# A change to a kernel

A Trainium2 kernel in Tile for eight cores. Each change is traced through the code before it is run; then its result is given, and at the end why.

## The inputs

From the reference program:

~~~python
D_MODEL = 1024
BATCH = 1
SEQ = 4096
DEPTH = 1
HEAD_DIM = 64
MIX_WIDTH = D_MODEL
ATTN_WIDTH = MIX_WIDTH // 2
ATTN_Q_HEADS = ATTN_WIDTH // HEAD_DIM
ATTN_KV_HEADS = 2
KV_WIDTH = ATTN_KV_HEADS * HEAD_DIM
WINDOW = 128
ATTN_BLOCK = 128
RWKV_WIDTH = MIX_WIDTH // 4
RWKV_HEADS = RWKV_WIDTH // HEAD_DIM
DECAY_LORA = 64
ICLR_LORA = 64
RWKV_LN_EPS = 64e-5
GLA_VAL_WIDTH = MIX_WIDTH // 4
GLA_HEADS = 4
GLA_VAL_DIM = GLA_VAL_WIDTH // GLA_HEADS
GLA_KEY_WIDTH = GLA_VAL_WIDTH // 2
GLA_KEY_DIM = GLA_KEY_WIDTH // GLA_HEADS
GLA_GATE_LORA = 16
GLA_GATE_NORMALIZER = 16.0
GLA_CHUNK = 64
IN_SPLITS = (ATTN_WIDTH, KV_WIDTH, KV_WIDTH, ATTN_WIDTH,
             3 * RWKV_WIDTH, RWKV_WIDTH,
             GLA_KEY_WIDTH, GLA_KEY_WIDTH, GLA_VAL_WIDTH, GLA_VAL_WIDTH)
IN_WIDTH = 2 * ATTN_WIDTH + 2 * KV_WIDTH + 4 * RWKV_WIDTH + 2 * GLA_KEY_WIDTH + 2 * GLA_VAL_WIDTH
NORM_EPS = 1e-6
kernel_name = "hybrid_swa_rwkv7_gla_parallel_heads"
~~~

The reference program's inputs, by name, type and shape, before any split over the cores:

~~~text
x: bfloat16 [1, 4096, 1024]
c: bfloat16 [1, 1024]
ada_w: bfloat16 [1, 1024, 3072]
ada_b: bfloat16 [1, 3072]
norm_pre: bfloat16 [1, 1024]
norm_post: bfloat16 [1, 1024]
w_in: bfloat16 [1, 1024, 3072]
w_out: bfloat16 [1, 1024, 1024]
attn_sinks: bfloat16 [1, 8]
rwkv_mu_rkv: bfloat16 [1, 768]
rwkv_mu_w: bfloat16 [1, 1024]
rwkv_mu_a: bfloat16 [1, 1024]
rwkv_w0: bfloat16 [1, 256]
rwkv_w1: bfloat16 [1, 1024, 64]
rwkv_w2: bfloat16 [1, 64, 256]
rwkv_a0: bfloat16 [1, 256]
rwkv_a1: bfloat16 [1, 1024, 64]
rwkv_a2: bfloat16 [1, 64, 256]
rwkv_k_k: bfloat16 [1, 256]
rwkv_k_a: bfloat16 [1, 256]
rwkv_r_k: bfloat16 [1, 4, 64]
rwkv_ln_w: bfloat16 [1, 256]
rwkv_ln_b: bfloat16 [1, 256]
gla_gk1: bfloat16 [1, 1024, 16]
gla_gk2: bfloat16 [1, 16, 128]
gla_gk_b: bfloat16 [1, 128]
gla_norm_w: bfloat16 [1, 64]
~~~

## The kernel

This version passes the check below. Parts that the changes do not touch are left out, as marked.

~~~python
import numpy as np
import ml_dtypes
from concourse import mybir, bass
from concourse.libnrt import (
    PhysicalAddress,
    get_dma_mask_from_physical,
    logical_to_physical_core_id,
)
BF = mybir.dt.bfloat16
F32 = mybir.dt.float32
U16 = mybir.dt.uint16
A = mybir.AluOpType
AF = mybir.ActivationFunctionType
AX = mybir.AxisListType
GROUPS = [list(range(8))]
ALL = ("core_a", "core_b", "hbm")
NP_BF = ml_dtypes.bfloat16
def input_shard_spec():
    return {"ada_w": (None, None, ALL), "ada_b": (None, ALL)}
def _constants():
    t = np.arange(128)
    ident = np.eye(128)
# ... lines 23 to 72 left out
def _per_core():
    tab = np.zeros((8, 128, 12), np.float32)
    for c in range(8):
        tab[c, :, 0] = 1.0 if c > 0 else 0.0
        for j in range(1, 8):
            tab[c, :, j] = 1.0 if j == c else 0.0
    return tab
def kernel(tc, ins, outs, dbg=None):
# ... lines 81 to 92 left out
    V, S, P, PE = nc.vector, nc.scalar, nc.gpsimd, nc.tensor
# ... lines 94 to 98 left out
    ):
        S.preload_act_table_set("natural_log_exp_and_others")
        rot = [0]
        def bank(tag):
            if tag == "pB":
                rot[0] ^= 1
                tag = f"t{rot[0]}"
            return gr.tile([128, 512], F32, name=tag, tag=tag, bufs=2 if tag == "pA" else 1)
        def pair(p):
            if p == 2:
                return bank("t0"), bank("t1")
            if p == 3:
                return bank("pA"), bank("pA")
            return bank(f"w{p}a"), bank(f"w{p}b")
        def after(later, earlier):
            tc.add_manual_dep(later.ins, earlier.ins.name, mybir.DependencyInfo(mybir.DependencyClass.NoSync, mybir.DependencyReason.DATA), reason="table order")
# ... lines 115 to 118 left out
        def sb(shape, dt, name, pool=ap):
            return pool.tile(shape, dt, name=name, tag=share.get(name, name))
# ... lines 121 to 125 left out
        def C(name):
            o, n = offs[name]
            return cst[:, o : o + n]
        arena = sb([128, 29696], BF, "arena", wp)
        W = {}
# ... lines 131 to 134 left out
        def win(k, col, n):
            for (lo, hi), t in W.items():
                if lo <= col and col + n <= hi:
                    return t[:, k, col - lo : col - lo + n]
# ... lines 139 to 141 left out
        TK = w_out_f[:, 0:4096].rearrange("p (a i n) -> p a i n", a=2, i=4)
        X = w_out_f[:, 4096:6144].rearrange("p (a i e n) -> p a i e n", a=2, i=4, e=2)
        GS = arena[:, 24576:28672].rearrange("p (a i n) -> p a i n", a=2, i=4)
# ... lines 145 to 183 left out
        def load_w(lo, hi, eng):
            for (a, b), t in W.items():
                if a <= lo and hi <= b:
                    return eng.dma_start(out=t[:, :, lo - a : hi - a], in_=w_src[:, :, lo:hi])
# ... lines 188 to 193 left out
        Z = sb([128, 2, 8, 4, 64], BF, "Z")
# ... lines 195 to 226 left out
        Q = nc.sync
        gate_dma = Q.dma_start(out=gk1[:], in_=ins["gla_gk1"][0].rearrange("(k p) n -> p k n", p=128))
        tc.add_manual_dep(gate_dma.ins, mine_inst.ins.name, mybir.DependencyInfo(mybir.DependencyClass.Sync, mybir.DependencyReason.DATA), reason="weights behind the broadcast")
        def load(*a_, **k_):
            d = Q.dma_start(*a_, **k_)
            after(d, gate_dma)
# ... lines 233 to 258 left out
        def par(nm, j=0):
            o, n = rb[nm]
            return pvb[:, o + j : o + j + 1]
        def parn(nm):
            o, n = rb[nm]
            return pvb[:, o : o + n]
# ... lines 265 to 325 left out
        def project(col, n=128, rhs_lo=128, rhs_n=512):
            ps = bank("pA")
            for k in range(8):
                PE.matmul(ps[0:n, 0:rhs_n], win(k, col, n), hT[:, k, rhs_lo : rhs_lo + rhs_n], start=k == 0, stop=k == 7)
            return ps
        lastnle = []
        tanhs = []
        def tanh(o, i_, **kw):
            t = S.activation(o, i_, AF.Tanh, **kw)
            for l_ in lastnle:
                after(t, l_)
            tanhs.append(t)
        def shift_mix(j, o):
            col = 1280 + 128 * j
            ps = project(col)
            hp = bank("w1a")
            for k in range(8):
                PE.matmul(hp[:, 0:1], win(k, col, 128), hT[:, k, 127:128], start=k == 0, stop=k == 7)
            t1 = wk.tile([128, 514], BF, name="t1", tag="t1")
            mu = par("rwkv_mu_rkv", j)
            S.activation(t1[:, 2:514], ps[:], AF.Copy, scale=mu)
            S.activation(t1[:, 1:2], hp[:, 0:1], AF.Copy, scale=mu)
            V.scalar_tensor_tensor(o, ps[:], omu[:, j : j + 1], t1[:, 1:513], A.mult, A.add)
            return o
# ... lines 350 to 359 left out
        def key(p):
# ... lines 361 to 363 left out
            sq = wk.tile([128, 512], BF, name="sq", tag="bA", bufs=3)
            P.tensor_tensor(sq[:], kraw[p], kraw[p], A.mult)
            ps = bank("w1b")
            PE.matmul(ps[:], blk2[:, p, :], sq[:], start=True, stop=True)
            ssk = wk.tile([128, 512], F32, name="ssk", tag="fA")
# ... lines 369 to 371 left out
            rn = wk.tile([128, 512], F32, name="rn", tag="fB")
# ... lines 373 to 390 left out
        rr, vv, rt, at, bt, kt, bonus = [], [], [], [], [], [], []
        def project_rv(p):
            rv.append((shift_mix(0 + p, rrk[:, p, :]), shift_mix(4 + p, sb([128, 512], BF, f"vv{p}")[:])))
        rv = []
        lws = []
        for p in range(2):
            ps = bank("pB")
            PE.matmul(ps[:], w2a[:, 0, 128 * p : 128 * p + 128], lmid[:], start=True, stop=True)
            lw = wk.tile([128, 512], F32, name="lw", tag="fA")
# ... lines 400 to 408 left out
        def prepare(p):
            lw = lws[p]
            bcum = wk.tile([128, 512], F32, name="bcum", tag="fB")
# ... lines 412 to 419 left out
            def chunks(ap_):
                return ap_.rearrange("p (c t) -> p c t", t=64)
# ... lines 422 to 429 left out
            am = wk.tile([128, 512], BF, name="am", tag="bB", bufs=3)
# ... lines 431 to 434 left out
            km = wk.tile([128, 512], BF, name="km", tag="bC", bufs=3)
# ... lines 436 to 439 left out
            rkk = wk.tile([128, 512], BF, name="rkk", tag="rkk")
# ... lines 441 to 448 left out
        def add_bonus(p, rkk):
            ps = bank("pA")
            PE.matmul(ps[:], hblk[:, p, :], rkk[:], start=True, stop=True)
            bo = sb([128, 512], BF, f"bonus{p}")
            V.tensor_mul(bo[:], ps[:], vv[p])
            bonus.append(bo)
        QT = sb([128, 2, 8, 64], BF, "QT")
        MT = sb([128, 2, 8, 128], BF, "MT")
        P.memset(MT[:], 0.0)
        Yl = sb([128, 2, 8, 64], BF, "Yl")
        def chunk_phase(p):
# ... lines 460 to 467 left out
            UA = wk.tile([128, 4, 2, 2, 64], BF, name="UA", tag=f"UA{p}", bufs=1)
            Tt = wk.tile([128, 4, 2, 64], BF, name="Tt", tag=f"Tt{p}", bufs=1)
            AkV = wk.tile([128, 4, 2, 64], BF, name="AkV", tag=f"AkV{p}", bufs=1)
            def tview(t):
                return t[:].rearrange("p (i e t) -> p i e t", i=4, e=2)
# ... lines 473 to 520 left out
            for c in range(2):
                qm, dy = (b_[:].rearrange("p (i n) -> p i n", i=4) for b_ in pair(p))
                sl = slice(64 * c, 64 * c + 64)
                for i in range(4):
                    for e in range(2):
                        es = slice(64 * e, 64 * e + 64)
                        W_ = X[sl, p, i, e, 0:64]
# ... lines 528 to 563 left out
        gab = wk.tile([128, 512], F32, name="gab", tag="fA")
# ... lines 565 to 573 left out
        gd = wk.tile([128, 512], F32, name="gd", tag="fB")[:].rearrange("p (i t) -> p i t", t=128)
        V.tensor_tensor(gd, gb4, gb4[:, :, 63:64].to_broadcast([128, 4, 128]), A.subtract)
        V.tensor_scalar(gd, gd, 80.0, -80.0, A.min, A.max)
        gep = wk.tile([128, 512], BF, name="gep", tag="t1")
        gem = wk.tile([128, 512], BF, name="gem", tag="t1")
# ... lines 579 to 598 left out
        def q_proj(g):
            ps = project(128 * g)
            for e in range(2):
                S.activation(q_aug[0:64, 2 * g + e, :], ps[64 * e : 64 * e + 64, :], AF.Copy, scale=0.125)
# ... lines 603 to 664 left out
        def exchange(dst, src):
            with tc.collective(replica_groups=GROUPS, shared_outs=[dst], sems=1) as cc:
                inc = cc.remote_dma_broadcast_einops(dst, src[:], remote_sem=cc.sems[0], repeat="R p f -> S p R f")
                cc.wait_inc(cc.sems[0], inc, acquire=[dst])
# ... lines 669 to 672 left out
        def texp(*a_, **k_):
            t = S.activation(*a_, **k_)
            after(t, table[0])
            exps.append(t)
        def attend(i, g, cur, prv):
            for h4 in range(4):
                lq = q_aug[:, 4 * g + h4, 128 * i : 128 * i + 128]
                hs_ = slice(128 * h4, 128 * h4 + 128)
                PE.matmul(prv[:, hs_], lq, k_aug[:, g, 128 * i : 128 * i + 128], start=True, stop=True)
                PE.matmul(cur[:, hs_], lq, k_aug[:, g, 128 * i + 128 : 128 * i + 256], start=True, stop=True)
            V.copy_predicated(cur[:].rearrange("p (h t) -> p h t", h=4), prevm[:].unsqueeze(1).to_broadcast([128, 4, 128]), prv[:].rearrange("p (h t) -> p h t", h=4))
            nm = wk.tile([128, 4], F32, name="nm", tag="nm", bufs=4)
            V.tensor_reduce(nm[:], cur[:].rearrange("p (h t) -> p h t", h=4), AX.X, A.max)
            skg = sinks[:, 4 * g : 4 * g + 4]
            V.scalar_tensor_tensor(nm[:], nm[:], -1.0, nsinks[:, 4 * g : 4 * g + 4], A.mult, A.min)
            es_ = wk.tile([128, 4], F32, name="es", tag="es", bufs=4)
            V.tensor_tensor(es_[:], skg, nm[:], A.add)
            texp(es_[:], es_[:], AF.Exp)
            rs = wk.tile([128, 4], F32, name="rs", tag="rs", bufs=4)
            Pm = wk.tile([128, 512], BF, name="Pm", tag="bA", bufs=3)[:].rearrange("p (h t) -> p h t", h=4)
            for h4 in range(4):
                hs_ = slice(128 * h4, 128 * h4 + 128)
                texp(Pm[:, h4, :], cur[:, hs_], AF.Exp, bias=nm[:, h4 : h4 + 1], accum_out=rs[:, h4 : h4 + 1])
            def rest():
                V.tensor_tensor(rs[:], rs[:], es_[:], A.add)
                V.reciprocal(rs[:], rs[:])
                dg = wk.tile([128, 512], BF, name="dg", tag="bC", bufs=3)[:].rearrange("p (h t) -> p h t", h=4)
                pt = cur
                for h4 in range(4):
                    hs_ = slice(128 * h4, 128 * h4 + 128)
                    V.tensor_scalar_mul(dg[:, h4, :], C("ident"), rs[:, h4 : h4 + 1])
                    PE.matmul(pt[:, hs_], Pm[:, h4, :], dg[:, h4, :], start=True, stop=True)
                PT = wk.tile([128, 4, 128], BF, name="PT", tag="PT")
                S.copy(PT[:].rearrange("p h t -> p (h t)"), pt[:])
                PTc = wk.tile([128, 512], BF, name="PTc", tag="bB", bufs=3)[:].rearrange("p (h t) -> p h t", h=4)
                V.tensor_tensor(PTc, PT[:], C("causal_t").unsqueeze(1).to_broadcast([128, 4, 128]), A.mult)
                op = cur
                for e in range(2):
                    o = op[64 * e : 64 * e + 64, 0:256]
                    PE.matmul(o, Va[:, i, 64 * g : 64 * g + 64], PT[:, e::2, :], start=True, stop=False)
                    PE.matmul(o, dV[:, i, 64 * g : 64 * g + 64], PTc[:, e::2, :], start=False, stop=True)
                S.copy(att[:, 2 * g : 2 * g + 2, 128 * i : 128 * i + 128], op[:, 0:256].rearrange("p (u t) -> p u t", u=2))
            return rest
        epsr = sb([128, 1], F32, "epsr")
        V.memset(epsr[:], 64e-5)
        epsg = sb([128, 1], F32, "epsg")
        V.memset(epsg[:], 1e-5)
        Hall = arena[:, 27520:28416].rearrange("p (j n) -> p j n", j=7)
        def fold_rwkv():
            ps = bank("t1")
            V.tensor_copy(Hall[:, 0, :].rearrange("p (u n) -> p u n", u=2), xa_r[:, 0, :].rearrange("p (u n) -> p u n", u=2)[:, :, 128:192])
            for j in range(1, 7):
                for p in range(2):
                    o = ps[:, 256 * p + 64 * (j % 4) : 256 * p + 64 * (j % 4) + 64]
                    PE.matmul(o, xa[p][:, j, 0:128], Hall[:, j - 1, 64 * p : 64 * p + 64], start=True, stop=True)
                    V.tensor_tensor(Hall[:, j, 64 * p : 64 * p + 64], o, xa[p][:, j, 128:192], A.add)
            ps = bank("t1")
            for j in range(7):
                PE.matmul(ps[:, 0:128], idt[:, j, :], Hall[:, j, :], start=j == 0, stop=j == 6)
            for e in range(2):
                es = slice(64 * e, 64 * e + 64)
                V.tensor_copy(SinBD[es, :, es], ps[es, 0:128].rearrange("p (u n) -> p u n", u=2))
        def head_norm(m, wy):
            yps = pair(wy)
            for u in range(2):
                o = yps[u][:]
                if m == 0:
                    PE.matmul(o, SinBD[:, u, :], GT[u][:], start=True, stop=False)
                    PE.matmul(o, C("ident"), Yloc[u][:], start=False, stop=True)
                else:
                    PE.matmul(o, SgBD[:, 128 * u : 128 * u + 128], qg[:], start=True, stop=False)
                    PE.matmul(o, C("ident"), Gloc[:, u, :], start=False, stop=True)
            ysq = wk.tile([128, 1024], BF, name="ysq", tag="UA1", bufs=1)
            ri = wk.tile([128, 1024], BF, name="ri", tag="UA0", bufs=1)
            for u in range(2):
                us = slice(512 * u, 512 * u + 512)
                S.activation(ysq[:, us], yps[u][:], AF.Square)
                mp = bank("pA")
                PE.matmul(mp[:], C("mean_blk"), ysq[:, us], start=True, stop=True)
                lr = wk.tile([128, 512], F32, name="lr", tag="fB")
                texp(lr[:], mp[:], AF.Ln, bias=epsg[:] if m else epsr[:])
                texp(ri[:, us], lr[:], AF.Exp, scale=-0.5)
                V.scalar_tensor_tensor(un[:, 2 * m + u, :], yps[u][:], hln[:, 4:5] if m else hln[:, u : u + 1], ri[:, us], A.mult, A.mult)
                if m == 0:
                    V.scalar_tensor_tensor(un[:, u, :], un[:, u, :], hln[:, 2 + u : 3 + u], bonus[u][:], A.add, A.add)
        ps = project(2304)
        gq = sb([128, 512], BF, "gq")
        S.activation(gq[:], ps[:], AF.Copy, scale=float(32.0**-0.5))
        ps_k = project(2432)
        gkt = sb([128, 512], BF, "gkt")
        S.copy(gkt[:], ps_k[:])
        Vg = sb([128, 4, 256], BF, "Vg")
        for i in range(4):
            ps = bank("pA")
            for k in range(8):
                PE.matmul(ps[:, 0:256], hT[:, k, 128 + 128 * i : 256 + 128 * i], win(k, 2560, 256), start=k == 0, stop=k == 7)
            S.copy(Vg[:, i, :], ps[:, 0:256])
        pv00 = attend(0, 0, bank("w0a"), bank("w1b"))
        pv00()
        pv01 = attend(0, 1, bank("w0b"), bank("w1b"))
        pv01()
        pv10 = attend(1, 0, bank("w1a"), bank("w1b"))
        pv10()
        pv11 = attend(1, 1, bank("w0a"), bank("w1b"))
        pv11()
        V.tensor_mul(gkt[:], gkt[:], gem[:])
        for h in range(4):
            hs_ = slice(32 * h, 32 * h + 32)
            eng = V if h % 2 == 0 else P
            eng.tensor_mul(Zq[hs_, :, h, :], gq[hs_, :].rearrange("p (i t) -> p i t", t=128), gep[hs_, :].rearrange("p (i t) -> p i t", t=128))
        qg = sb([128, 512], BF, "qg")
        V.tensor_mul(qg[:], gq[:], gef[:])
        ktok = sb([128, 4, 128], BF, "ktok")
        ps_t = bank("pB")
        for i in range(4):
            tok = slice(128 * i, 128 * i + 128)
            PE.matmul(ps_t[:, tok], gkt[:, tok], C("ident"), start=True, stop=True)
        S.copy(ktok[:].rearrange("p i t -> p (i t)"), ps_t[:])
        for i in range(4):
            tok = slice(128 * i, 128 * i + 128)
            ps = bank("pB")
            PE.matmul(ps[:], gkt[:, tok], Zq[:, i, :, :].rearrange("p h t -> p (h t)"), start=True, stop=True)
            graw = wk.tile([128, 512], BF, name="graw", tag=("Tt0", "AkV0", "Tt1", "AkV1")[i], bufs=1)
            S.copy(graw[:], ps[:])
            P.tensor_tensor(Gat[:, i, :].rearrange("p (h t) -> p h t", h=4), graw[:].rearrange("p (h t) -> p h t", h=4), C("causal_t").unsqueeze(1).to_broadcast([128, 4, 128]), A.mult)
        Rst = sb([128, 5, 64], BF, "Rst")
        Rf = sb([128, 64], F32, "Rf")
        for i in range(4):
            ps = bank("pB")
            for h in range(4):
                PE.matmul(ps[32 * h : 32 * h + 32, 0:64], ktok[:, i, 32 * h : 32 * h + 32], Vg[:, i, 64 * h : 64 * h + 64], start=True, stop=True, tile_position=(0, 32 * h))
            nxt = gde[:, i + 1 : i + 2]
            if i == 0:
                V.tensor_scalar_mul(Rf[:], ps[:, 0:64], nxt)
            else:
                V.tensor_tensor(Rf[:], ps[:, 0:64], Rf[:], A.add)
                V.tensor_scalar_mul(Rf[:], Rf[:], nxt)
            V.tensor_copy(Rst[:, i + 1, :], Rf[:])
        V.tensor_copy(xchg_g[:, 0:64], Rf[:])
        V.tensor_copy(xchg_g[:, 64:65], gde[:, 5:6])
        V.memset(xchg_g[:, 65:66], 0.0)
        Gloc = arena[:, 28672:29696].rearrange("p (u n) -> p u n", u=2)
        for u in range(2):
            ps = bank("pB")
            for i in range(4):
                for e in range(2):
                    h = 2 * u + e
                    o = ps[64 * e : 64 * e + 64, 128 * i : 128 * i + 128]
                    PE.matmul(o, Vg[:, i, 64 * h : 64 * h + 64], Gat[:, i, 128 * h : 128 * h + 128], start=True, stop=i == 0)
                    if i > 0:
                        PE.matmul(o, Rst[:, i, :], Zq[:, i, h, :], start=False, stop=True)
            S.copy(Gloc[:, u, :], ps[:])
        exchange(xa_g, xchg_g)
        nc.sync.dma_start(out=w_out[:], in_=ins["w_out"][0].rearrange("(k p) n -> p k n", p=128))
        xr = Z[:].rearrange("p a c z t -> p (a c z t)").rearrange("p (i d) -> p i d", i=4)
        nc.sync.dma_start(out=xr, in_=x[0, bass.ds(pid * 512, 512), :].rearrange("(i p) d -> p i d", p=128))
        ot = xr
        sga = sb([128, 4, 512], BF, "sga")
        sgr = sb([128, 2, 512], BF, "sgr")
        sgg = sb([128, 2, 512], BF, "sgg")
        ng = [0]
        def gate(col, o):
            ps = project(col)
            ng[0] ^= 1
            e_ = arena[:, 25472 + 1024 * ng[0] : 26496 + 1024 * ng[0]].bitcast(F32)
            S.activation(e_, ps[:], AF.Exp, scale=-1.0)
            sg = arena[:, 8832 + 512 * ng[0] : 9344 + 512 * ng[0]]
            S.activation(e_, e_, AF.Ln, bias=1.0)
            S.activation(sg, e_, AF.Exp, scale=-1.0)
            V.tensor_copy(o, ps[:])
            V.tensor_tensor(o, o, sg, A.mult)
        Sg = sb([128, 64], F32, "Sg")
        Sga = sb([128, 64], F32, "Sga")
        gDr = sb([128, 8], F32, "gDr")
        def fold_gla():
            gm = arena[:, 6144:7040].bitcast(F32).rearrange("p (n j) -> p n j", j=7)
            gsc = arena[:, 7040:7936].bitcast(F32).rearrange("p (n j) -> p n j", j=7)
            pass
            P.tensor_copy(gDr[:, 0:7], xa_g[:, 0:7, 64])
            P.memset(gDr[:, 0:1], 0.0)
            P.tensor_copy(gm, xa_g[:, 0:7, 0:64].rearrange("p j n -> p n j"))
            gdb = arena[:, 7936:8832].bitcast(F32).rearrange("p (n j) -> p n j", j=7)
            P.tensor_copy(gdb, gDr[:, 0:7].unsqueeze(1).to_broadcast([128, 64, 7]))
            V.tensor_tensor_scan(gsc.rearrange("p n j -> p (n j)"), gdb.rearrange("p n j -> p (n j)"), gm.rearrange("p n j -> p (n j)"), 0.0, A.mult, A.add)
            V.tensor_tensor(gsc, gsc, tab[:, 1:8].unsqueeze(1).to_broadcast([128, 64, 7]), A.mult)
            V.tensor_reduce(Sga[:], gsc, AX.X, A.add)
            for h in range(4):
                hs_ = slice(32 * h, 32 * h + 32)
                P.tensor_copy(SgBD[hs_, 64 * h : 64 * h + 64], Sga[hs_, :])
        def apply_gates(i):
            cols = slice(128 * i, 128 * i + 128)
            for t, dst in ((sga, att[:, :, cols]), (sgr, un[:, 0:2, cols]), (sgg, un[:, 2:4, cols])):
                V.tensor_mul(dst, dst, t[:, :, cols])
        def finish(i, pr):
            banks = pair(pr)
            tok = slice(128 * i, 128 * i + 128)
            yps = []
            s2 = wk.tile([128, 2], F32, name="s2", tag="s2")
            for hf in range(2):
                ps = banks[hf]
                for k in range(8):
                    PE.matmul(ps[:], att[:, k, tok] if k < 4 else un[:, k - 4, tok], w_out[:, k, 512 * hf : 512 * hf + 512], start=k == 0, stop=k == 7)
                S.activation(arena[:, 28672:29184], ps[:], AF.Square, accum_out=s2[:, hf : hf + 1])
                o1 = wk.tile([128, 512], BF, name="o1", tag="o1", bufs=2)
                V.tensor_tensor(o1[:], ps[:], gg_row[:, 512 * hf : 512 * hf + 512], A.mult)
                yps.append(o1)
            s1 = wk.tile([128, 1], F32, name="s1", tag="s1")
            V.tensor_tensor(s1[:], s2[:, 0:1], s2[:, 1:2], A.add)
            texp(s1[:], s1[:], AF.Ln, scale=1.0 / 1024, bias=eps6[:])
            texp(s1[:], s1[:], AF.Exp, scale=-0.5)
            for hf in range(2):
                fs = slice(512 * hf, 512 * hf + 512)
                V.scalar_tensor_tensor(ot[:, i, fs], yps[hf][:], s1[:], xr[:, i, fs], A.mult, A.add)
        fold_rwkv()
        gate(2176, sgr[:, 1, :])
        fold_gla()
        gate(896, sga[:, 1, :])
        gate(1024, sga[:, 2, :])
        gate(768, sga[:, 0, :])
        gate(2944, sgg[:, 1, :])
        gate(1152, sga[:, 3, :])
        gate(2816, sgg[:, 0, :])
        gate(2048, sgr[:, 0, :])
        pv20 = attend(2, 0, bank("w0b"), bank("w1b"))
        pv20()
        gg = sb([128, 8], F32, "gg")
        V.tensor_mul(gg[:], ada[:, 16:24], parn("norm_post"))
        gg_hi = sb([128, 8], BF, "gg_hi")
        gg_lo = sb([128, 8], BF, "gg_lo")
        V.tensor_copy(gg_hi[:], gg[:])
        V.tensor_sub(gg_lo[:], gg[:], gg_hi[:])
        gg_row = sb([128, 1024], BF, "gg_row")
        for hf in range(2):
            ps = bank("pA")
            for k in range(4):
                kk = 4 * hf + k
                PE.matmul(ps[:, 128 * k : 128 * k + 128], gg_hi[:, kk : kk + 1].to_broadcast([128, 128]), C("ident"), start=True, stop=False)
                PE.matmul(ps[:, 128 * k : 128 * k + 128], gg_lo[:, kk : kk + 1].to_broadcast([128, 128]), C("ident"), start=False, stop=True)
            S.copy(gg_row[:, 512 * hf : 512 * hf + 512], ps[:])
        head_norm(0, 2)
        head_norm(1, 2)
        pv21 = attend(2, 1, bank("w1a"), bank("w1b"))
        pv21()
        pv30 = attend(3, 0, bank("w1a"), bank("w1b"))
        pv31 = attend(3, 1, bank("w0b"), bank("w1b"))
        apply_gates(0)
        finish(0, 3)
        apply_gates(1)
        finish(1, 2)
        pv30()
        pv31()
        apply_gates(2)
        finish(2, 1)
        apply_gates(3)
        finish(3, 0)
        tc.no_sync_barrier()
        parts = ((0, 0, 512), (0, 512, 1024), (1, 0, 1024), (2, 0, 1024), (3, 0, 512), (3, 512, 1024))
        recv = [arena[:, 7168 * i : 7168 * i + 7168].rearrange("p (r d) -> p r d", r=7) for i in range(4)]
        out_v = out[0].rearrange("(r i p) d -> i p r d", r=8, p=128)
        with tc.collective(replica_groups=GROUPS, shared_outs=recv, sems=len(parts)) as cc:
            for arm in tc.SwitchCoreId([mybir.EngineType.Pool], n=256):
                r = arm.logical % 8
                base = arm.logical - r
                dst = logical_to_physical_core_id(base, arm.node_id_4)
                to = PhysicalAddress.from_phys(dst)
                def mask(q):
                    return get_dma_mask_from_physical(logical_to_physical_core_id(base + q, arm.node_id_4), dst)
                if r:
                    for q, (i, lo, hi) in enumerate(parts):
                        cc.remote_dma(recv[i][:, r - 1, lo:hi], ot[:, i, lo:hi], remote_sem=cc.sems[q], pid=to.pnc, routing_id=arm.pa.rid, dma_engine_mask=mask(r))
                else:
                    cc.wait_entry_barrier(synchronizes=recv)
                    n = sum(bin(mask(q)).count("1") for q in range(1, 8))
                    for q, (i, lo, hi) in enumerate(parts):
                        cc.wait_inc(cc.sems[q], n, acquire=[recv[i][:, :, lo:hi]])
            for i, lo, hi in parts:
                nc.sync.dma_start(out=out_v[i][:, 0, lo:hi], in_=ot[:, i, lo:hi], cond=(pid == 0), cond_hint=True)
                nc.sync.dma_start(out=out_v[i][:, 1:8, lo:hi], in_=recv[i][:, :, lo:hi], cond=(pid == 0), cond_hint=True)
~~~

## The check

Each version is built for the chip and then run in the instruction-level simulator with its race detector on. The run must end, and the outputs must be finite and agree with the reference within bounds. A version can fail by a data race, a semaphore race, a deadlock, NaN or inf, wrong values, a read of memory that it has not written, or a refusal by the build. The simulator fills memory that was never written with NaN and refuses most reads of bytes that still belong to an earlier tile. Tile gives a tile its slot at its first write; tiles of one tag take their slots in the order in which the code first writes them, while other ready work may be reordered; a deadlock over slots is found when the kernel is built.

## Change 1, to the kernel above

~~~diff
--- before.py
+++ after.py
@@ -910,21 +910,21 @@
                 PE.matmul(ps[:, 128 * k : 128 * k + 128], gg_lo[:, kk : kk + 1].to_broadcast([128, 128]), C("ident"), start=False, stop=True)
             S.copy(gg_row[:, 512 * hf : 512 * hf + 512], ps[:])
         head_norm(0, 2)
+        pv30 = attend(3, 0, bank("w1a"), bank("w1b"))
+        pv31 = attend(3, 1, bank("w0b"), bank("w1b"))
         head_norm(1, 2)
         pv21 = attend(2, 1, bank("w1a"), bank("w1b"))
         pv21()
-        pv30 = attend(3, 0, bank("w1a"), bank("w1b"))
-        pv31 = attend(3, 1, bank("w0b"), bank("w1b"))
         apply_gates(0)
         finish(0, 3)
+        pv30()
         apply_gates(1)
         finish(1, 2)
-        pv30()
         pv31()
         apply_gates(2)
-        finish(2, 1)
+        finish(2, 0)
         apply_gates(3)
-        finish(3, 0)
+        finish(3, 1)
         tc.no_sync_barrier()
         parts = ((0, 0, 512), (0, 512, 1024), (1, 0, 1024), (2, 0, 1024), (3, 0, 512), (3, 512, 1024))
         recv = [arena[:, 7168 * i : 7168 * i + 7168].rearrange("p (r d) -> p r d", r=7) for i in range(4)]
~~~

### Trace

1. Hunks, in the diff's order.
 (a) `pv30 = attend(3, 0, bank("w1a"), bank("w1b"))` and `pv31 = attend(3, 1, bank("w0b"), bank("w1b"))` move ahead of `head_norm(1, 2)` and `pv21 = attend(2, 1, bank("w1a"), bank("w1b"))`. PSUM tags: w1a, w0b, w1b. SBUF tags: bA, nm, es, rs.
 (b) `pv30()` moves between `finish(0, 3)` and `apply_gates(1)`. Tags bC, PT, bB; writes att columns 384:512.
 (c) `pv31()` stays after `finish(1, 2)`.
 (d) `finish(2, 1)` becomes `finish(2, 0)`, and `finish(3, 0)` becomes `finish(3, 1)`: tags w0a/w0b and w1a/w1b swap.

2. Slots. `bank` uses `bufs=2 if tag == "pA" else 1`, so w1a, w0b and w1b have one bank each. In `attend`, `prv` is last read by `copy_predicated`. `cur` lives longer: the closure has `pt = cur`, `op = cur`, and `S.copy(att[...], op[:, 0:256]...)` is its last reader. A `cur` bank therefore comes free only after the matching `rest()` has run.

3. w1b in (a). The uses by pv30, pv31 and pv21 follow in turn. Each prv is written by four matmuls and read by one `copy_predicated`, which needs only that call's own cur. For pv30 and pv31 this closes: w1a is free after earlier work (pv10 finished with it), and w0b is free after `pv20()`.

4. `head_norm(1, 2)` between them: `pair(2)` gives t0 and t1; `mp` uses pA; ysq, ri and lr use UA1, UA0 and fB. None is held by pv30 or pv31, and un rows 2 and 3 are not touched by attention. It can run.

5. w1a in pv21. The tile order for tag w1a in the new code is: pv30's cur, then pv21's cur, then finish(3, 1)'s first bank. Question: can pv21's first write, `PE.matmul(cur[:, hs_], lq, ...)`, get the bank? It needs pv30's cur released. That cur's last accessor is the `S.copy` into att in `pv30()`, which the code places after `pv21()` and `finish(0, 3)`. In the old code `pv21()` preceded pv30's attend, so the bank was free by then.

6. Could ready work be reordered so that `pv30()` runs ahead of pv21's attend? Its inputs rs, es, Pm and cur are ready once pv30's attend is done, so its first two Vector instructions may go early. Next it allocates `dg = wk.tile(..., name="dg", tag="bC", bufs=3)` and writes it with `V.tensor_scalar_mul(dg[:, h4, :], ...)`. Tiles of one tag are first written in code order. On tag bC the code writes pv21's dg in `pv21()` before pv30's dg in `pv30()`. Three buffers do not lift that order. Nothing skips the chain: pv30's `PE.matmul(pt[:, hs_], Pm[:, h4, :], dg[:, h4, :], ...)` needs dg.

7. What pv21's dg needs: `rs[:, h4 : h4 + 1]`, made by `texp(Pm[:, h4, :], cur[:, hs_], ..., accum_out=rs...)`, which reads pv21's cur. That cur is written only once w1a is free. The circle closes: pv21's cur waits for pv30's release of w1a; the release waits for pv30's matmuls and copy, which wait for pv30's dg; pv30's dg waits in tag order for pv21's dg; pv21's dg waits for pv21's rs, hence for pv21's cur. The same circle stands through tag PT (`S.copy(PT[:]...)`) and through bB (PTc), so no single one of them is needed for it.

8. Does a different bank break it? pv21 is given "w1a" literally, with no rotation, since only "pB" rotates in `bank`. No other slot is available to that tag.

9. Other SBUF tags: bA has three buffers and, around this place, pv30, pv31 and pv21 each hold one Pm; three fit. nm, es and rs have four buffers. These do not add a wait that matters.

10. `finish(0, 3)` before `pv30()`: `pair(3)` gives two pA tiles, reading att and un columns 0:128, while pv30 writes columns 384:512, so there is no overlap. It reads w_out and needs no w1a. It does not help the circle.

11. (d): `finish(2, 0)` takes w0a, w0b after `pv31()` has released w0b, and `finish(3, 1)` takes w1a, w1b after pv30 and pv21. `finish(2, 0)` reads att columns 256:384, written by pv20 and pv21. Taken alone the swap is consistent. The operands are legal, since nothing new is introduced in shape or engine.

12. Weighing. Steps 5 to 7 give a wait cycle over slots that holds on every schedule, because both links (one w1a bank, and first-write order in bC) are fixed by the code. It is met while slots are assigned, before any run, so no race or wrong value can precede it. The forecast is a deadlock found at build.

Verdict before the run: it deadlocks (chance of passing: 4 in 100).

### Result

The version deadlocked.

~~~text
concourse.bass_interp.DeadlockException: Deadlock detected!
Tile w1a_2574 (needed by I-2577, InstMatmult from kernel.py::682) is waiting for a slot of tag 'w1a' (without tag= or offset=, a tile's tag is its name) of pool 'gr' (bufs=1); all of that tag's slots are held by w1a_2506.
If the tiles on a line above must be live at the same time, raise bufs= for their tag or give some of them another tag.
Core 0, ins I-2579, InstMatmult from kernel.py::682 deadlocked waiting for instruction I-2577, InstMatmult from kernel.py::682 to start in instruction I-2579
Core 0, ins I-2581, InstMatmult from kernel.py::682 deadlocked waiting for instruction I-2577, InstMatmult from kernel.py::682 to start in instruction I-2581
Core 0, ins I-2584, InstCopyPredicated from kernel.py::683 deadlocked waiting for instruction I-2579, InstMatmult from kernel.py::682 to complete in instruction I-2584
Core 0, ins I-2584, InstCopyPredicated from kernel.py::683 deadlocked waiting for instruction I-2583, InstMatmult from kernel.py::682 to complete in instruction I-2584
Core 0, ins I-2584, InstCopyPredicated from kernel.py::683 deadlocked waiting for instruction I-25
~~~

## Trying a fix

Step 5 found it: w1a_2574, needed by I-2577, is pv21's cur, and w1a_2506, the holder with bufs=1, is pv30's. A repair can give pv21 a bank outside that circle; w0a is idle from `pv11()` until `finish(2, 0)`, and the moved attends stay put.

~~~diff
--- before.py
+++ after.py
@@ -914,5 +914,5 @@
         pv31 = attend(3, 1, bank("w0b"), bank("w1b"))
         head_norm(1, 2)
-        pv21 = attend(2, 1, bank("w1a"), bank("w1b"))
+        pv21 = attend(2, 1, bank("w0a"), bank("w1b"))
         pv21()
         apply_gates(0)
~~~

Three score tiles now live in w1a, w0b and w0a, and each w1b tile ends at its own `copy_predicated`. `pv21()` precedes `pv30()` and `pv31()`, so bC, bB and PT keep a workable order. Three Pm tiles fit bA, and three sets fit nm, es and rs. `finish(2, 0)` takes w0a after `pv21()` and w0b after `pv31()`. The remaining risk is a second circle through a left-out line, which seems small. Chance of passing: 93 in 100.

The patched version passed the check.

The run confirms that with pv21's cur in w0a the build finds a slot order and the outputs pass; it was not run on a chip. The patch cures the fault for the check and keeps every line that the change moved. It gives up little: `finish(2, 0)` now reuses pv21's bank, but it reads pv21's part of att anyway. By the stated rules, calling `pv30()` ahead of pv21's attend would also break the circle; that was not run.

## Why change 1 failed

The deciding rule is the stated one that tiles of one tag are first written in code order: it keeps the part of `pv30()` that frees w1a behind the first writes of `pv21()`, which need the scores that pv21's attend makes in w1a. Before the change `pv21()` stood ahead of pv30's attend, so pv21's cur had left w1a by then, and the order of the `dg` tiles on bC agreed with the order of the banks.

On a chip. The build stops while the instructions are being ordered, so no program exists and nothing reaches a chip.

The trace in hindsight. Steps 5 to 7 decided it, and they hold. The message shows the slot wait between two w1a tiles; the printed part does not show the bC link, which rests on the stated first-write rule. The links through PT and bB fit the code, but no run isolated them. Step 8 asks whether another bank is chosen by rotation and rightly finds none; a bank named in the code is another matter, and the patched version names one. It keeps the swapped `finish(2, 0)` and `finish(3, 1)` and the place of `pv30()`, in line with the finding of steps 10 and 11 that these do no harm.

To carry over. When a two-part call is split so that its PSUM bank is held until a later closure, check that nothing which that closure must wait for, by data or by the first-write order of a tag, itself needs a slot that only the closure can free. Here that was a second tile of the one-slot tag, whose own closure comes first in tag order.
